# A change to a kernel

A Trainium2 kernel in raw Bass. Each change is traced through the code before it is run; then its result is given, and at the end why.

## The inputs

From the reference program:

~~~python
D_MODEL = 1024
BATCH = 1
SEQ = 512
DEPTH = 2
CHUNK = 64
EPS = 1e-6
GROUP_WIDTH = 256
N_MIXERS = 4
MIX_WIDTH = GROUP_WIDTH * N_MIXERS
SSD_HEADS = 4
SSD_HEAD_DIM = 64
SSD_INNER = SSD_HEADS * SSD_HEAD_DIM
SSD_GROUPS = 2
SSD_STATE = 64
SSD_CONV = 4
SSD_CONV_DIM = SSD_INNER + 2 * SSD_GROUPS * SSD_STATE
GDN_HEADS = 4
GDN_HEAD_DIM = 64
GDN_INNER = GDN_HEADS * GDN_HEAD_DIM
GDN_CONV = 4
GLA_HEADS = 4
GLA_KEY_DIM = 32
GLA_VAL_DIM = 64
GLA_KEY_WIDTH = GLA_HEADS * GLA_KEY_DIM
GLA_VAL_WIDTH = GLA_HEADS * GLA_VAL_DIM
GLA_GATE_RANK = 16
GLA_GATE_NORMALIZER = 16.0
DSA_HEADS = 4
DSA_HEAD_DIM = 64
IDX_HEADS = 8
IDX_DIM = 32
DSA_TOPK_MAX = 256
DSA_QBLOCK = 128
MEM_TOKENS = 256
MEM_HEADS = 4
MEM_HEAD_DIM = 64
MEM_WIDTH = MEM_HEADS * MEM_HEAD_DIM
PEER_HEADS = 8
PEER_NKEYS = 128
PEER_EXPERTS = PEER_NKEYS * PEER_NKEYS
PEER_QDIM = 128
PEER_TOPK = 16
PEER_BLOCK = 32
IN_WIDTH = sum(IN_SIZES)
kernel_name = "hybrid_chunk_causal_trunk"
~~~

The reference program's inputs, by name, type and shape:

~~~text
x: float32 [1, 512, 1024]
mem: float32 [1, 256, 1024]
mix_norm: float32 [2, 1024]
w_in: float32 [2, 1024, 3268]
ssd_conv_w: float32 [2, 4, 512]
ssd_conv_b: float32 [2, 512]
ssd_dt_bias: float32 [2, 4]
ssd_a_log: float32 [2, 4]
ssd_d: float32 [2, 4]
ssd_norm: float32 [2, 256]
gdn_conv_w: float32 [2, 4, 768]
gdn_a_log: float32 [2, 4]
gdn_dt_bias: float32 [2, 4]
gdn_norm: float32 [2, 64]
gla_w_gate: float32 [2, 16, 128]
gla_b_gate: float32 [2, 128]
gla_norm: float32 [2, 64]
dsa_q_norm: float32 [2, 64]
dsa_k_norm: float32 [2, 64]
idx_k_norm: float32 [2, 32]
w_out: float32 [2, 1024, 1024]
xattn_norm: float32 [2, 1024]
mem_norm: float32 [2, 1024]
xattn_wq: float32 [2, 1024, 256]
xattn_wk: float32 [2, 1024, 256]
xattn_wv: float32 [2, 1024, 256]
xattn_wo: float32 [2, 256, 1024]
xattn_q_norm: float32 [2, 64]
xattn_k_norm: float32 [2, 64]
ffn_norm: float32 [2, 1024]
peer_w_query: float32 [2, 1024, 1024]
peer_sub_keys: float32 [2, 8, 2, 128, 64]
peer_u: float32 [2, 16384, 1024]
peer_v: float32 [2, 16384, 1024]
~~~

## The kernel

This version passes the check below. Parts that the changes do not touch are left out, as marked.

~~~python
import numpy as np
import concourse.bass as bass
from concourse import mybir
f32 = mybir.dt.float32
u32 = mybir.dt.uint32
ALU = mybir.AluOpType
ACT = mybir.ActivationFunctionType
AX = mybir.AxisListType
P = 128
D, T, L = 1024, 512, 2
NT, ND = T // P, D // P
EPS = 1e-6
NEG = -1.0e30
TAKEN = -3.0e38
H, HD = 4, 64
MEM = 256
TOPK_KEYS = 128
PH, NK, PK, NE = 8, 128, 16, 16384
# ... lines 19 to 28 left out
TMW = 1460
class Columns:
    def __init__(self, widths):
        self.at, n = {}, 0
        for name, w in widths:
            self.at[name] = (n, w)
            n += w
        self.n = n
PAR = Columns([("mix_g", 8), ("xattn_g", 8), ("mem_g", 8), ("ffn_g", 8), ("conv_w", 40), ("conv_b", 10),
               ("gla_b", 1), ("dt_bias", 8), ("a_log", 8), ("ssd_d", 4), ("ssd_norm", 256),
               ("gdn_norm", 64), ("gla_norm", 64), ("q_norm", 64), ("k_norm", 64), ("ik_norm", 32),
               ("xq_norm", 64), ("xk_norm", 64), ("w_gate", 128), ("ffn_row", 1024)])
CON = Columns([("ident", 128), ("upper", 128), ("above", 128), ("ones", 128), ("neg4", 512),
               ("inv_mask", 7 * 128), ("gla_mask", 6 * 32), ("hm64", 2), ("hm32", 4), ("bd_ssd", 256),
               ("bd_gdn", 256), ("bd_gla", 256), ("bones", 128), ("eps", 1), ("one", 1), ("iota", 16),
               ("valid", 128), ("zero", 1), ("base", 2)])
M_X = 0
M_PAR = M_X + NT * D
M_CON = M_PAR + PAR.n
M_SMALL = M_CON + CON.n
M_TM = M_SMALL + 256
M_QK = M_TM + NT * TMW
M_IQ = M_QK + 2 * T
M_GLR = M_IQ + 2 * T
M_Y = M_GLR + T
M_RING = M_Y + NT * D
M_FM = M_RING
M_TMP = M_FM + 10 * T
M_CI = M_RING + NSLOT * SLOT
M_HT = M_CI + 10 * (T + 4)
M_WB = M_HT + ND * T
M_END = M_WB + ND * D
ARENA = 53100
STOP, LAYERS = None, L
def constants():
    c = np.zeros((P, CON.n), np.float32)
    i, j = np.arange(P)[:, None], np.arange(P)[None, :]
    def put(name, a):
        o, w = CON.at[name]
        c[:, o:o + w] = a
    put("ident", i == j)
    put("upper", i <= j)
    put("above", i > j)
    put("ones", 1)
    put("neg4", np.tile(np.where(i > j, NEG, 0.0), (1, 4)))
    put("inv_mask", np.concatenate([((i // (2 * b) == j // (2 * b)) & (i % (2 * b) < b) & (j % (2 * b) >= b))
                                    for b in (1, 2, 4, 8, 16, 32, 64)], 1))
    s, t = np.arange(P)[:, None] % 32, np.arange(32)[None, :]
    put("gla_mask", np.concatenate([((s // (2 * b) == t // (2 * b)) & (s % (2 * b) < b) & (t % (2 * b) >= b))
                                    for b in (16, 8, 4, 2, 1)] + [s == t], 1))
    put("hm64", i // 64 == np.arange(2)[None])
    put("hm32", i // 32 == np.arange(4)[None])
    k = np.arange(256)[None]
    put("bd_ssd", i // 64 == k // 128)
    put("bd_gdn", i // 64 == (k % 128) // 64)
    put("bd_gla", i // 32 == k // 64)
    put("bones", i // 64 == j // 64)
    put("eps", EPS)
    put("one", 1)
    put("iota", np.arange(16)[None])
    put("valid", np.where((i < 64) & (j >= 64), NEG, 0.0))
    put("base", np.array([[0, NE]]))
    return c
class Kernel:
    def __init__(self, nc, dram, marks):
        self.nc, self.dram, self.marks = nc, dram, marks
        self.arena = nc.alloc_sbuf_tensor("arena", [P, ARENA], f32)
        self.ps = nc.alloc_psum_tensor("ps", [P, 8, 512], f32)
        self.sems = []
        self.pe_done, self.act_done, self.dve_done, self.pool_done = (
            self.sem(n) for n in ("pe_done", "act_done", "dve_done", "pool_done"))
# ... lines 100 to 109 left out
    def mark(self, engine, name):
        return self.marks.get((engine, name), 1)
# ... lines 112 to 129 left out
        self.K, self.p, self.end = K, start, end
# ... lines 131 to 137 left out
        self.K, self.engine, self.eng = K, engine, eng
        self.done = {"pe": K.pe_done, "act": K.act_done, "dve": K.dve_done, "pool": K.pool_done}[engine]
    def inc(self, ins, name=None):
        ins.then_inc(self.done, 1)
        self.K.count[self.engine] += 1
        if name is not None:
            self.K.marks[(self.engine, name)] = self.K.count[self.engine]
    def own(self):
        self.eng.wait_ge(self.done, self.K.count[self.engine])
    def link(self, ins, name=None):
        self.inc(ins, name)
        self.own()
def bc(ap, axis, n):
    shape = list(ap.shape)
    shape.insert(axis, n)
    return ap.unsqueeze(axis).broadcast_to(shape)
def norm_transpose(K, tag, src, nt, gain, dst, xn, small, side=None):
# ... lines 155 to 157 left out
    with nc.Block() as block:
        @block.scalar
        def _(act):
# ... lines 161 to 166 left out
            for k in range(1, ND, 2):
                act.wait_ge(K.pe_done, K.mark("pe", (tag, k)))
                a.inc(nc.scalar.activation(dst[:, k, :], K.ps[:, k, 0:nt * P], ACT.Copy,
                                           scale=gain[:, k:k + 1]))
        @block.vector
        def _(dve):
# ... lines 173 to 176 left out
            v.link(nc.vector.reciprocal(rinv, rinv))
# ... lines 178 to 202 left out
def project(K, l, hT):
# ... lines 204 to 215 left out
    def evacuate(step, eng, copy, parity):
        for u, (n, j) in enumerate(units):
            if u % 2 != parity:
                continue
# ... lines 220 to 227 left out
    with nc.Block() as block:
# ... lines 229 to 256 left out
        def _(act):
            evacuate(Steps(K, "act", act), act, lambda o, i: nc.scalar.activation(o, i, ACT.Copy), 1)
# ... lines 259 to 286 left out
def gates(K, tmp):
# ... lines 288 to 294 left out
    with nc.Block() as block:
        @block.vector
        def _(dve):
            v = Steps(K, "dve", dve)
            bias = K.par("dt_bias")
            v.inc(nc.vector.tensor_tensor(xs[:, :, 0:4], tm[:, :, TM_DT:TM_DT + 4], bc(bias[:, 0:4], 1, NT), ALU.add))
            v.inc(nc.vector.tensor_tensor(xs[:, :, 4:8], tm[:, :, TM_A:TM_A + 4], bc(bias[:, 4:8], 1, NT), ALU.add),
# ... lines 302 to 307 left out
            v.inc(nc.vector.tensor_tensor(al, sp8, bc(nega, 1, NT), ALU.mult), "decays")
# ... lines 309 to 345 left out
def make_rh(K, v, grp, rh):
    nc = K.nc
    for c in range(NT):
        v.inc(nc.vector.tensor_tensor(rh[:, c, :].rearrange("p (h t) -> p h t", h=H),
                                      bc(K.al[:, c, 4 * grp:4 * grp + 4], 2, P), bc(K.con("upper"), 1, H), ALU.mult),
              ("rh", grp, c))
def head_expand(ap, width=HD):
    return bc(ap, 3, width)
def ssd(K, tmp):
# ... lines 355 to 365 left out
    hv = lambda a: a.rearrange("p c (h d) -> p c h d", h=H)
    with nc.Block() as block:
        @block.vector
        def _(dve):
# ... lines 370 to 377 left out
            for c in range(NT):
                dve.wait_ge(K.pe_done, K.mark("pe", ("ssd cb", c | 1)))
                dve.wait_ge(K.act_done, K.mark("act", ("ssd dec", c)))
                v.inc(nc.vector.tensor_tensor(
                    m[:, c, :].rearrange("p (g h t) -> p g h t", g=2, h=2),
                    dec[:, c, :].rearrange("p (g h t) -> p g h t", g=2, h=2),
                    bc(K.ps[:, 4 + c // 2, (c % 2) * 256:(c % 2) * 256 + 256].rearrange("p (g t) -> p g t", g=2), 2, 2),
# ... lines 385 to 387 left out
            v.link(nc.vector.tensor_tensor(stm, bank, bc(K.con("bd_ssd"), 1, NT), ALU.mult))
            v.link(nc.vector.tensor_copy(hs[:, 1, :], stm[:, 0, :]), ("ssd h", 1))
            for c in (1, 2):
                v.link(nc.vector.tensor_tensor(hv(hs)[:, c + 1, :, :], hv(hs)[:, c, :, :], bc(tot[:, c, :], 2, HD), ALU.mult))
# ... lines 392 to 395 left out
            v.inc(nc.vector.tensor_tensor(hv(o2), hv(xtm), bc(bc(K.par("ssd_d"), 1, NT), 3, HD), ALU.mult))
# ... lines 397 to 404 left out
            v.link(nc.vector.reciprocal(rinv, rinv))
# ... lines 406 to 409 left out
        def _(pe):
# ... lines 411 to 426 left out
            for c in range(NT):
# ... lines 428 to 430 left out
                for h in range(H):
                    last = nc.tensor.matmul(K.ps[:, c // 2, (c % 2) * 256 + h * HD:(c % 2) * 256 + h * HD + HD],
                                            m[:, c, h * P:(h + 1) * P], xd[:, c, h * HD:(h + 1) * HD], start=True, stop=True)
# ... lines 434 to 440 left out
        def _(act):
            a = Steps(K, "act", act)
            act.wait_ge(K.pe_done, K.mark("pe", "ssd transposes"))
            for i in range(2):
                a.inc(nc.scalar.activation(xtm[:, :, i * P:(i + 1) * P], K.ps[:, 4 + i, :].rearrange("p (c n) -> p c n", c=NT),
                                           ACT.Copy))
            a.inc(nc.scalar.activation(btm, K.ps[:, 6, :].rearrange("p (c n) -> p c n", c=NT), ACT.Copy), "ssd xtm")
# ... lines 448 to 458 left out
def gated_head_norm(K, v, dve, tag, o, o2, gate, ssq, rinv, norm, y):
    nc = K.nc
    h16 = lambda a: a.rearrange("p c (h d) -> p (c h) d", h=H)
    dve.wait_ge(K.act_done, K.mark("act", tag + "square"))
    v.link(nc.vector.tensor_reduce(ssq, h16(o2), AX.X, ALU.add))
    v.link(nc.vector.tensor_scalar(ssq, ssq, 1.0 / HD, EPS, ALU.mult, ALU.add), tag + "mean")
    dve.wait_ge(K.act_done, K.mark("act", tag + "root"))
    v.link(nc.vector.reciprocal(rinv, rinv))
    v.link(nc.vector.tensor_tensor(h16(o), h16(o), bc(rinv, 2, HD), ALU.mult))
    v.link(nc.vector.tensor_tensor(h16(o), h16(o), bc(norm, 1, NT * H), ALU.mult))
# ... lines 469 to 477 left out
def gdn(K, tmp):
# ... lines 479 to 501 left out
    hv = lambda a: a.rearrange("p c (h d) -> p c h d", h=H)
# ... lines 503 to 506 left out
    with nc.Block() as block:
        @block.vector
        def _(dve):
# ... lines 510 to 513 left out
            for i in range(2):
                v.inc(nc.vector.scalar_tensor_tensor(fm[:, 4 + i, :], fm[:, 4 + i, :], HD ** -0.5, n2[:, i, :], ALU.mult, ALU.mult))
# ... lines 516 to 525 left out
            for c in range(NT):
                dve.wait_ge(K.act_done, K.mark("act", ("gdn dec", c)))
                for i in range(2):
                    dve.wait_ge(K.pe_done, K.mark("pe", ("gdn kk", c, i)))
                    bank = (2 * c + i) % 8
                    v.inc(nc.vector.tensor_tensor(
                        atq[:, c, i, :, :].rearrange("p (k h) t -> p k h t", k=2),
                        K.ps[:, bank, :].rearrange("p (k h t) -> p k h t", k=2, h=2),
                        bc(dec[:, c, 256 * i:256 * i + 256].rearrange("p (h t) -> p h t", h=2), 1, 2), ALU.mult),
                        ("gdn atq", c, i))
            dve.wait_ge(K.pe_done, K.mark("pe", ("exponents", 1, NT - 1)))
            v.inc(nc.vector.tensor_copy(t_, bc(ident, 1, 16)))
            v.inc(nc.vector.tensor_copy(tt, bc(ident, 1, 16)))
            v.own()
            masks = K.con("inv_mask", 7, P)
            for lv in range(LEVELS):
                if lv:
                    dve.wait_ge(K.pe_done, K.mark("pe", ("gdn p1", lv - 1, 3)))
                for c in range(NT):
                    v.inc(nc.vector.tensor_tensor(
                        am[:, 4 * c:4 * c + 4, :].rearrange("p (i h) t -> p i h t", i=2), atq[:, c, :, 0:2, :],
                        bc(bc(masks[:, lv, :], 1, 2), 1, 2), ALU.mult), ("gdn am", lv, c))
# ... lines 548 to 570 left out
            for c in range(NT):
# ... lines 572 to 576 left out
                if c < NT - 1:
# ... lines 578 to 580 left out
                    else:
                        v.link(nc.vector.tensor_tensor(s1, K.ps[:, 3, 0:256], K.con("bd_gdn"), ALU.mult))
                        sh = s.rearrange("p (h d) -> p h d", h=H)
                        dve.wait_ge(K.pe_done, K.mark("pe", ("gdn qs", c)))
                        v.link(nc.vector.tensor_tensor(sh, sh, bc(tot[:, c, :], 2, HD), ALU.mult))
# ... lines 586 to 589 left out
                else:
                    dve.wait_ge(K.pe_done, K.mark("pe", ("gdn qk", c)))
                    v.link(nc.vector.tensor_tensor(hv(o)[:, c], K.ps[:, 1, 0:256].rearrange("p (h d) -> p h d", h=H),
                                                   bc(cum[:, c, :], 2, HD), ALU.mult))
# ... lines 594 to 597 left out
        def _(pe):
# ... lines 599 to 649 left out
            for c in range(NT):
                for h in range(H):
                    last = nc.tensor.matmul(K.ps[:, c // 2, (c % 2) * 256 + h * HD:(c % 2) * 256 + h * HD + HD], tt[:, 4 * c + h, :],
                                            vtm[:, c, h * HD:(h + 1) * HD], start=True, stop=True)
            p.inc(last, "gdn u")
            for c in range(NT):
                for h in range(H):
# ... lines 657 to 659 left out
            for c in range(NT):
# ... lines 661 to 677 left out
                for h in range(H):
                    last = nc.tensor.matmul(K.ps[:, 0, h * HD:(h + 1) * HD], atq[:, c, h // 2, 2 + h % 2, :],
                                            vnew[:, c, h * HD:(h + 1) * HD], start=True, stop=True)
# ... lines 681 to 684 left out
        def _(act):
            a = Steps(K, "act", act)
            act.wait_ge(K.pe_done, K.mark("pe", "gdn v tm"))
            for i in range(2):
                a.inc(nc.scalar.activation(vtm[:, :, i * P:(i + 1) * P], K.ps[:, 6 + i, :].rearrange("p (c n) -> p c n", c=NT), ACT.Copy),
# ... lines 690 to 702 left out
            for i in range(2):
                a.inc(nc.scalar.activation(ktm[:, :, i * P:(i + 1) * P], K.ps[:, 6 + i, :].rearrange("p (c n) -> p c n", c=NT), ACT.Copy),
                      "gdn tm")
            for lv in range(LEVELS):
                for g in range(4):
# ... lines 708 to 710 left out
                    a.inc(nc.scalar.activation(p1[:, 4 * g:4 * g + 4, :].rearrange("p m t -> p (m t)"), K.ps[:, g, :], ACT.Copy),
# ... lines 712 to 714 left out
def gla(K, tmp):
# ... lines 716 to 721 left out
    qm, qb, kb = tmp(H, T), tmp(2, H, T), tmp(2, T)
    acc, att = tmp(512), tmp(NT, H, P)
# ... lines 724 to 735 left out
    with nc.Block() as block:
        @block.vector
        def _(dve):
# ... lines 739 to 746 left out
            for h in range(H):
# ... lines 748 to 751 left out
            v.inc(nc.vector.tensor_tensor(kdf.rearrange("p (c t) -> p c t", c=NT), bc(glast, 2, P), gc3, ALU.subtract), "gla tail")
            def scaled(n):
# ... lines 754 to 756 left out
                if b:
                    dve.wait_ge(K.act_done, K.mark("act", ("gla e", n)))
                    v.inc(nc.vector.tensor_tensor(qb[:, n % 2], qm, bc(e[:, n % 2, :], 1, H), ALU.mult))
# ... lines 760 to 767 left out
            def collect(n):
                dve.wait_ge(K.pe_done, K.mark("pe", ("gla level", n)))
                if LV[n] == 64:
                    src = K.ps[0:64, 0:2, :].rearrange("p b (c x) -> p (b c) x", c=2).rearrange("p c (h t) -> p c h t", h=H)
                    v.inc(nc.vector.tensor_copy(att[0:64, :, :, 64:P], src), ("gla collected", n))
                elif LV[n] == 32:
                    for q in range(2):
                        rows = slice(64 * q, 64 * q + 32)
                        v.inc(nc.vector.tensor_copy(att[rows, :, :, 64 * q + 32:64 * q + 64],
                                                    K.ps[rows, 2 + q, :].rearrange("p (c h t) -> p c h t", c=NT, h=H)),
                              ("gla collected", n))
                else:
                    v.own()
                    v.inc(nc.vector.tensor_tensor(part.rearrange("p (x t) -> p x t", t=32), K.ps[:, mb(n), :].rearrange("p (x t) -> p x t", t=32),
                                                  bc(gmask[:, n - 2, :], 1, 16), ALU.mult), ("gla collected", n))
# ... lines 783 to 794 left out
            for m in range(4):
                rows = slice(32 * m, 32 * m + 32)
                v.inc(nc.vector.tensor_copy(att[rows, :, :, 32 * m:32 * m + 32],
                                            acc[rows, :].rearrange("p (c h t) -> p c h t", c=NT, h=H)), "gla att")
# ... lines 799 to 802 left out
            v.link(nc.vector.tensor_tensor(stt, K.ps[:, 6:8, :].rearrange("p b (c n) -> p (b c) n", c=2),
                                           bc(K.con("bd_gla"), 1, NT), ALU.mult))
# ... lines 805 to 812 left out
        def _(act):
# ... lines 814 to 825 left out
            a.inc(nc.scalar.activation(kdt, K.ps[:, 4, :].rearrange("p (c n) -> p c n", c=NT), ACT.Copy), "gla kd tm")
            gated_head_norm_act(K, a, act, "gla ", o, o2, tm[:, :, TM_R:TM_R + 256], gate, ssq, rinv)
        @block.tensor
        def _(pe):
# ... lines 830 to 869 left out
            for c in range(NT):
# ... lines 871 to 873 left out
                for h in range(H):
                    last = nc.tensor.matmul(K.ps[:, c // 2, base + h * HD:base + h * HD + HD], att[:, c, h, :],
                                            v_tm[:, c, h * HD:(h + 1) * HD], start=(c == 0), stop=True,
                                            skip_group_check=True)
            p.inc(last, "gla o")
def small_norm(K, v, dve, a_mark, name, ssq, rinv, width):
    nc = K.nc
    dve.wait_ge(K.act_done, K.mark("act", a_mark))
    v.link(nc.vector.tensor_scalar(ssq, ssq, 1.0 / width, EPS, ALU.mult, ALU.add), name + " mean")
    dve.wait_ge(K.act_done, K.mark("act", name + " root"))
    v.link(nc.vector.reciprocal(rinv, rinv))
def dsa(K, tmp, l):
    nc = K.nc
    tm = K.at(M_TM, NT, TMW)
    y = K.at(M_Y, NT, D)
    iq = K.at(M_IQ, 2, T)
    sq = tmp(NT, 384)
    ssq, rinv = tmp(NT, 6), tmp(NT, 6)
    kd2, ik4 = tmp(NT, P), tmp(NT, P)
    qf, km, ikm = tmp(2, T), tmp(2, T), tmp(4, T)
    iw = tmp(NT, 8)
    score, work, rl = tmp(T), tmp(T), tmp(2, T)
    m8, mb, sb = tmp(8), tmp(T), tmp(2, T)
    pr, mx, den, rden = tmp(2, T), tmp(2), tmp(16), tmp(16)
    pt = tmp(2, T)
    ident = K.con("ident")
    hm64, hm32 = K.con("hm64"), K.con("hm32")
    h4 = lambda a: a.rearrange("p (h d) -> p h d", h=H)
    q_tm, k_tm, ik_tm = tm[:, :, TM_Q:TM_Q + 256], tm[:, :, TM_K:TM_K + 64], tm[:, :, TM_IK:TM_IK + 32]
    v_tm = tm[:, :, TM_DV:TM_DV + 64]
    with nc.Block() as block:
        @block.sync
# ... lines 906 to 911 stand in the diff
            a.inc(nc.scalar.activation(sq[:, :, 0:320], tm[:, :, TM_Q:TM_Q + 320], ACT.Square))
            a.inc(nc.scalar.activation(sq[:, :, 320:352], ik_tm, ACT.Square), "dsa squares")
            act.wait_ge(K.dve_done, K.mark("dve", "dsa mean"))
            a.inc(nc.scalar.activation(rinv, ssq, ACT.Sqrt), "dsa root")
            act.wait_ge(K.pe_done, K.mark("pe", "dsa transposes"))
            for i in range(2):
                a.inc(nc.scalar.activation(qf[:, i, :], K.ps[:, i, :], ACT.Copy), "dsa q")
            for c in range(NT):
                w = (c + 1) * P
                for h in range(8):
                    n = 8 * c + h
                    act.wait_ge(K.pe_done, K.mark("pe", ("dsa index", n)))
                    if n >= 2:
                        act.wait_ge(K.dve_done, K.mark("dve", ("dsa weighed", n - 2)))
                    a.inc(nc.scalar.activation(rl[:, n % 2, 0:w], K.ps[:, n % 2, 0:w], ACT.Relu), ("dsa relu", n))
                for h in range(H):
                    n = 4 * c + h
                    act.wait_ge(K.dve_done, K.mark("dve", ("dsa max", n)))
                    if n >= 2:
# ... lines 931 to 940 stand in the diff
            dve.wait_ge(K.act_done, K.mark("act", "dsa squares"))
            for c in range(NT):
                v.inc(nc.vector.tensor_reduce(ssq[:, c, 0:5], sq[:, c, 0:320].rearrange("p (h d) -> p h d", d=HD), AX.X, ALU.add))
                v.inc(nc.vector.tensor_reduce(ssq[:, c, 5:6], sq[:, c, 320:352], AX.X, ALU.add))
            v.own()
            v.inc(nc.vector.tensor_scalar(ssq[:, :, 0:5], ssq[:, :, 0:5], 1.0 / HD, EPS, ALU.mult, ALU.add))
            v.link(nc.vector.tensor_scalar(ssq[:, :, 5:6], ssq[:, :, 5:6], 1.0 / 32, EPS, ALU.mult, ALU.add), "dsa mean")
            dve.wait_ge(K.act_done, K.mark("act", "dsa root"))
            v.link(nc.vector.reciprocal(rinv.rearrange("p a b -> p (a b)"), rinv.rearrange("p a b -> p (a b)")))
            for c in range(NT):
                v.inc(nc.vector.tensor_tensor(h4(q_tm[:, c, :]), h4(q_tm[:, c, :]), bc(rinv[:, c, 0:4], 2, HD), ALU.mult))
                v.inc(nc.vector.scalar_tensor_tensor(k_tm[:, c, :], k_tm[:, c, :], rinv[:, c, 4:5], K.par("k_norm"), ALU.mult, ALU.mult))
                v.inc(nc.vector.scalar_tensor_tensor(ik_tm[:, c, :], ik_tm[:, c, :], rinv[:, c, 5:6], K.par("ik_norm"), ALU.mult, ALU.mult))
            v.own()
            for c in range(NT):
                v.inc(nc.vector.tensor_tensor(h4(q_tm[:, c, :]), h4(q_tm[:, c, :]), bc(K.par("q_norm"), 1, H), ALU.mult))
                v.inc(nc.vector.tensor_copy(kd2[:, c, :].rearrange("p (r d) -> p r d", r=2), bc(k_tm[:, c, :], 1, 2)))
                v.inc(nc.vector.tensor_copy(ik4[:, c, :].rearrange("p (r d) -> p r d", r=4), bc(ik_tm[:, c, :], 1, 4)))
            v.inc(nc.vector.tensor_scalar(iw, tm[:, :, TM_IW:TM_IW + 8], 8 ** -0.5 * 32 ** -0.5, None, ALU.mult), "dsa rows")
            dve.wait_ge(K.pe_done, K.mark("pe", "dsa transposes"))
            for j in range(2):
                v.inc(nc.vector.tensor_scalar(km[:, j, :], K.ps[:, 2, :], hm64[:, j:j + 1], None, ALU.mult))
            for j in range(4):
                v.inc(nc.vector.tensor_scalar(ikm[:, j, :], K.ps[:, 3, :], hm32[:, j:j + 1], None, ALU.mult))
            K.marks[("dve", "dsa keys")] = K.count["dve"]
            v.own()
            for c in range(NT):
                w = (c + 1) * P
                if c:
                    for h in range(8):
                        n = 8 * c + h
                        dve.wait_ge(K.act_done, K.mark("act", ("dsa relu", n)))
                        if h == 0:
                            v.link(nc.vector.tensor_scalar(score[:, 0:w], rl[:, 0, 0:w], iw[:, c, 0:1], None, ALU.mult),
                                   ("dsa weighed", n))
                        else:
                            v.link(nc.vector.scalar_tensor_tensor(score[:, 0:w], rl[:, n % 2, 0:w], iw[:, c, h:h + 1], score[:, 0:w],
                                                                  ALU.mult, ALU.add), ("dsa weighed", n))
                    v.link(nc.vector.tensor_tensor(score[:, c * P:w], score[:, c * P:w], K.con("valid"), ALU.add))
                    for r in range(TOPK_KEYS // 8):
                        src = score if r == 0 else work
                        v.link(nc.vector.max(m8, src[:, 0:w]))
                        v.link(nc.vector.match_replace(work[:, 0:w], m8, src[:, 0:w], TAKEN))
                    v.link(nc.vector.tensor_scalar(mb[:, 0:w], work[:, 0:w], TAKEN / 2, NEG, ALU.is_gt, ALU.mult))
                    v.link(nc.vector.tensor_tensor(mb[:, c * P:w], mb[:, c * P:w], K.con("valid"), ALU.add))
                else:
                    for h in range(8):
                        K.marks[("dve", ("dsa weighed", h))] = K.count["dve"]
                    v.link(nc.vector.tensor_copy(mb[:, 0:P], K.con("valid")))
                for h in range(H):
                    n = 4 * c + h
                    dve.wait_ge(K.pe_done, K.mark("pe", ("dsa scores", n)))
                    if n >= 2:
                        dve.wait_ge(K.act_done, K.mark("act", ("dsa exp", n - 2)))
                    v.link(nc.vector.scalar_tensor_tensor(sb[:, n % 2, 0:w], K.ps[:, 2 + n % 2, 0:w], HD ** -0.5, mb[:, 0:w],
                                                          ALU.mult, ALU.add), ("dsa biased", n))
                    v.inc(nc.vector.tensor_reduce(mx[:, n % 2:n % 2 + 1], sb[:, n % 2, 0:w], AX.X, ALU.max, negate=True),
                          ("dsa max", n))
                for h in range(H):
                    n = 4 * c + h
                    if h == 0:
                        dve.wait_ge(K.act_done, K.mark("act", ("dsa exp", n + 3)))
                        v.link(nc.vector.reciprocal(rden[:, n:n + 4], den[:, n:n + 4]))
# ... lines 1004 to 1017 stand in the diff
            for k in range(c + 1):
                last = nc.tensor.matmul(K.ps[:, 6 + c % 2, h * HD:(h + 1) * HD], pt[:, n % 2, k * P:(k + 1) * P], v_tm[:, k, :],
                                        start=(k == 0), stop=(k == c))
            p.inc(last, ("dsa pv", n))
        @block.tensor
        def _(pe):
            p = Steps(K, "pe", pe)
            pe.wait_ge(K.dve_done, K.mark("dve", "dsa rows"))
            for i in range(4):
                for c in range(NT):
                    src = (q_tm[:, c, 0:P], q_tm[:, c, P:256], kd2[:, c, :], ik4[:, c, :])[i]
                    last = nc.tensor.transpose(K.ps[:, i, c * P:(c + 1) * P], src, ident)
            p.inc(last, "dsa transposes")
            pe.wait_ge(K.act_done, K.mark("act", "dsa q"))
            pe.wait_ge(K.dve_done, K.mark("dve", "dsa keys"))
            for c in range(NT):
                w = (c + 1) * P
                for h in range(8):
                    n = 8 * c + h
                    if n >= 2:
                        pe.wait_ge(K.act_done, K.mark("act", ("dsa relu", n - 2)))
                    p.inc(nc.tensor.matmul(K.ps[:, n % 2, 0:w], iq[:, h // 4, c * P:(c + 1) * P], ikm[:, h % 4, 0:w],
                                           start=True, stop=True), ("dsa index", n))
                for h in range(H):
                    n = 4 * c + h
                    if n >= 2:
# ... lines 1044 to 1052 stand in the diff
    with nc.Block() as block:
        @block.sync
        def _(sp):
            for i, name in enumerate(("xattn_wq", "xattn_wk", "xattn_wv")):
                sp.dma_start(K.at(M_RING + 2048 * i, ND, 256),
                             K.dram[name][bass.ds(l, 1), :, :].rearrange("a (k p) n -> p (a k) n", p=P)).then_inc(K.xw_sem, 16)
            sp.dma_start(K.at(M_RING + 6144, 2, D),
                         K.dram["xattn_wo"][bass.ds(l, 1), :, :].rearrange("a (k p) n -> p (a k) n", p=P)).then_inc(K.xw_sem, 16)
            sp.dma_start(K.at(M_CI, 2, D), K.dram["mem"][0].rearrange("(c p) d -> p c d", p=P)).then_inc(K.mem_sem, 16)
            sp.wait_ge(K.mem_sem, 16)
            sp.wait_ge(K.xw_sem, 64)
        @block.tensor
        def _(pe):
            p = Steps(K, "pe", pe)
            for k in range(ND):
                for c in range(NT):
                    last = nc.tensor.transpose(K.ps[:, k, c * P:(c + 1) * P], y[:, c, k * P:(k + 1) * P], K.con("ident"))
                p.inc(last, ("y transposed", k))
            pe.wait_ge(K.w_sem, 16)
            pe.wait_ge(K.act_done, K.mark("act", ("yT", 7)))
            pe.wait_ge(K.dve_done, K.mark("dve", ("yT", 6)))
            for c in range(NT):
                for n in range(2):
                    for k in range(ND):
                        last = nc.tensor.matmul(K.ps[:, 2 * c + n, :], yT[:, k, c * P:(c + 1) * P], w[:, k, n * 512:(n + 1) * 512],
                                                start=(k == 0), stop=(k == ND - 1))
                    p.inc(last, ("out", 2 * c + n))
        @block.scalar
        def _(act):
            a = Steps(K, "act", act)
            for k in range(1, ND, 2):
                act.wait_ge(K.pe_done, K.mark("pe", ("y transposed", k)))
                a.inc(nc.scalar.activation(yT[:, k, :], K.ps[:, k, :], ACT.Copy), ("yT", k))
# ... lines 1086 to 1090 left out
                v.inc(nc.vector.tensor_copy(yT[:, k, :], K.ps[:, k, :]), ("yT", k))
            for c in range(NT):
                for n in range(2):
                    dve.wait_ge(K.pe_done, K.mark("pe", ("out", 2 * c + n)))
                    xs = x[:, c, n * 512:(n + 1) * 512]
                    v.inc(nc.vector.tensor_tensor(xs, xs, K.ps[:, 2 * c + n, :], ALU.add))
def cross_attention(K, l, hT, mT, tmp):
    nc = K.nc
    x = K.at(M_X, NT, D)
    wq, wk, wv = (K.at(M_RING + 2048 * i, ND, 256) for i in range(3))
    wo = K.at(M_RING + 6144, 2, D)
    qkv = tmp(8, 256)
    sq = tmp(6, 256)
    ssq, rinv = tmp(24), tmp(24)
    qf, kf, km = tmp(2, T), tmp(2, MEM), tmp(2, 2, MEM)
    mx, den, rden = tmp(2), tmp(16), tmp(16)
    tmp = Temps(K, M_Y, M_RING)
    pr, pt = tmp(2, MEM), tmp(2, MEM)
    o, of = tmp(NT, 256), tmp(2, T)
    ident, hm64 = K.con("ident"), K.con("hm64")
    hd = lambda a: a.rearrange("p c (h d) -> p (c h) d", h=H)
    with nc.Block() as block:
        @block.sync
        def _(sp):
            sp.dma_start(K.at(M_WB, ND, D), K.dram["peer_wq"][bass.ds(l, 1), :, :].rearrange("a (k p) n -> p (a k) n", p=P)
                         ).then_inc(K.w_sem, 16)
        def score(pe, p, n):
            c, h = n // H, n % H
            if n >= 2:
# ... lines 1120 to 1136 stand in the diff
            p.inc(last, ("x pv", n))
        @block.tensor
        def _(pe):
            p = Steps(K, "pe", pe)
            for u in range(8):
                for k in range(ND):
                    if u < 4:
                        lhs, rhs = hT[:, k, u * P:(u + 1) * P], wq[:, k, :]
                    else:
                        lhs, rhs = mT[:, k, (u % 2) * P:(u % 2) * P + P], (wk if u < 6 else wv)[:, k, :]
                    last = nc.tensor.matmul(K.ps[:, u, 0:256], lhs, rhs, start=(k == 0), stop=(k == ND - 1))
                p.inc(last, ("x qkv", u))
            pe.wait_ge(K.dve_done, K.mark("dve", "x normed"))
            for i in range(2):
                for c in range(NT):
                    last = nc.tensor.transpose(K.ps[:, i, c * P:(c + 1) * P], qkv[:, c, i * P:(i + 1) * P], ident)
            for i in range(2):
                for c in range(2):
                    last = nc.tensor.transpose(K.ps[:, 2, (2 * i + c) * P:(2 * i + c + 1) * P], qkv[:, 4 + c, i * P:(i + 1) * P], ident)
# ... lines 1156 to 1167 stand in the diff
            p.inc(last, "x o transposes")
            pe.wait_ge(K.act_done, K.mark("act", "x of"))
            for c in range(NT):
                for n in range(2):
                    for k in range(2):
# ... lines 1173 to 1178 stand in the diff
            for u in range(8):
                act.wait_ge(K.pe_done, K.mark("pe", ("x qkv", u)))
                a.inc(nc.scalar.activation(qkv[:, u, :], K.ps[:, u, 0:256], ACT.Copy), "x v")
                if u < 6:
                    a.inc(nc.scalar.activation(sq[:, u, :], K.ps[:, u, 0:256], ACT.Square), "x squares")
            act.wait_ge(K.dve_done, K.mark("dve", "x mean"))
            a.inc(nc.scalar.activation(rinv, ssq, ACT.Sqrt), "x root")
            act.wait_ge(K.pe_done, K.mark("pe", "x transposes"))
            for i in range(2):
                a.inc(nc.scalar.activation(qf[:, i, :], K.ps[:, i, :], ACT.Copy), "x q")
            for n in range(16):
                act.wait_ge(K.dve_done, K.mark("dve", ("x max", n)))
                if n >= 2:
# ... lines 1192 to 1201 stand in the diff
        @block.vector
        def _(dve):
            v = Steps(K, "dve", dve)
            dve.wait_ge(K.act_done, K.mark("act", "x squares"))
            v.link(nc.vector.tensor_reduce(ssq, hd(sq), AX.X, ALU.add))
            v.link(nc.vector.tensor_scalar(ssq, ssq, 1.0 / HD, EPS, ALU.mult, ALU.add), "x mean")
            dve.wait_ge(K.act_done, K.mark("act", "x root"))
            v.link(nc.vector.reciprocal(rinv, rinv))
            v.link(nc.vector.tensor_tensor(hd(qkv[:, 0:6, :]), hd(qkv[:, 0:6, :]), bc(rinv, 2, HD), ALU.mult))
            v.inc(nc.vector.tensor_tensor(hd(qkv[:, 0:4, :]), hd(qkv[:, 0:4, :]), bc(K.par("xq_norm"), 1, 16), ALU.mult))
            v.inc(nc.vector.tensor_tensor(hd(qkv[:, 4:6, :]), hd(qkv[:, 4:6, :]), bc(K.par("xk_norm"), 1, 8), ALU.mult), "x normed")
            dve.wait_ge(K.pe_done, K.mark("pe", "x transposes"))
# ... lines 1214 to 1234 stand in the diff
                v.inc(nc.vector.tensor_tensor(xs, xs, K.ps[:, u, :], ALU.add))
M_PEER = M_TM
RING_U, RING_V = 8, 16
def peer_queries(K, l, hT, qT, scores, skb):
    nc = K.nc
    w = K.at(M_WB, ND, D)
    with nc.Block() as block:
        @block.tensor
        def _(pe):
            p = Steps(K, "pe", pe)
            pe.wait_ge(K.w_sem, 32)
            for h in range(PH):
                for k in range(ND):
                    last = nc.tensor.matmul(K.ps[:, h, :], w[:, k, h * P:(h + 1) * P], hT[:, k, :], start=(k == 0), stop=(k == ND - 1))
                p.inc(last, ("query", h))
            pe.wait_ge(K.sk_sem, 16)
            for n in range(NT * PH):
                c, h = n // PH, n % PH
                if n < PH:
                    pe.wait_ge(K.act_done, K.mark("act", ("query", h)))
                if n >= 8:
                    pe.wait_ge(K.dve_done, K.mark("dve", ("scored", n - 8)))
                p.inc(nc.tensor.matmul(K.ps[:, n % 8, 0:256], qT[:, h, c * P:(c + 1) * P], skb[:, h, :], start=True, stop=True),
                      ("scored", n))
        @block.scalar
        def _(act):
            a = Steps(K, "act", act)
            for h in range(PH):
                act.wait_ge(K.pe_done, K.mark("pe", ("query", h)))
                a.inc(nc.scalar.activation(qT[:, h, :], K.ps[:, h, :], ACT.Copy), ("query", h))
# ... lines 1265 to 1280 left out
def select_experts(K, v, dve, sc, S, idx, gate):
# ... lines 1282 to 1292 left out
    v.link(nc.vector.tensor_tensor(cand.rearrange("p (a b) -> p a b", a=PK), bc(s1[:, 0, :], 2, PK), bc(s1[:, 1, :], 1, PK), ALU.add))
# ... lines 1294 to 1303 left out
    for a in range(2):
        v.inc(nc.vector.tensor_tensor(S.hot[:, a], bc(S.pf[:, a, :], 2, PK), bc(K.con("iota"), 1, PK), ALU.is_equal))
    v.own()
    for a in range(2):
        v.inc(nc.vector.tensor_tensor(S.hot[:, a], S.hot[:, a], bc(S.if1[:, a, :], 1, PK), ALU.mult))
# ... lines 1309 to 1316 left out
        self.K, self.dve, self.n = K, dve, 0
    def inc(self, ins, name=None):
        ins.then_inc(self.K.chain, 1)
        self.n += 1
    def own(self):
        self.dve.wait_ge(self.K.chain, self.n)
    def link(self, ins, name=None):
        self.inc(ins)
        self.own()
# ... lines 1326 to 1328 left out
def peer(K, l, scores, h3, tmp):
# ... lines 1330 to 1339 left out
    gate, negm, ex, den = ([tmp(w) for _ in range(2)] for w in (PK, 1, PK, 1))
    coef = [tmp(PK) for _ in range(2)]
    sc = tmp(256)
    rden, dots, gl = tmp(1), tmp(PK), tmp(PK)
# ... lines 1344 to 1348 left out
    with nc.Block() as block:
        @block.vector
        def _(dve):
# ... lines 1352 to 1357 left out
            with dve.Fori(0, NT) as c:
                with dve.Fori(0, PAIRS) as hp:
                    turn = c * PAIRS + hp
                    lv = LoopSteps(K, dve)
                    for par in range(2):
# ... lines 1363 to 1369 left out
                        lv.link(nc.vector.reciprocal(rden, den[par]))
                        dve.wait_ge(K.gelu_done, turn * 2 + par + 1)
                        nc.vector.scalar_tensor_tensor(coef[par], gl, rden, ex[par], ALU.mult, ALU.mult).then_inc(K.coef_done, 1)
# ... lines 1373 to 1399 left out
        def _(act):
            with act.Fori(0, NT) as c:
                with act.Fori(0, PAIRS) as hp:
                    turn = c * PAIRS + hp
                    for par in range(2):
                        act.wait_ge(K.selected, turn * 2 + par + 1)
                        nc.scalar.activation(ex[par], gate[par], ACT.Exp, bias=negm[par], accum_out=den[par]).then_inc(K.soft_done, 1)
# ... lines 1407 to 1409 left out
                        for k in range(PK):
                            g = par * PK + k
                            act.wait_ge(K.v_free, turn * 2 * PK + RING_V + g - 3)
                            nc.scalar.activation(diag[k % 4], K.con("ident"), ACT.Copy, scale=coef[par][:, k:k + 1]
                                                 ).then_inc(K.diag_done, 1)
                act.wait_ge(K.v_free, c * PH * PK + RING_V + PH * PK)
                nc.scalar.activation(x[:, bass.ds(c, 1), :].rearrange("p a d -> p (a d)"),
                                     K.ps[:, 0:2, :].rearrange("p b n -> p (b n)"), ACT.Copy).then_inc(K.x_written, 1)
# ... lines 1418 to 1437 left out
def program(nc, dram, marks):
    K = Kernel(nc, dram, marks)
    K.ring_sem = [K.sem(f"ring{i}") for i in range(NSLOT)]
    K.w_sem, K.xw_sem, K.mem_sem, K.sk_sem, K.par_sem = (K.sem(n) for n in ("w_in_place", "xattn_w", "mem_in", "subkeys", "params"))
    K.u_free, K.v_free, K.selected, K.soft_done, K.gelu_done = (
        K.sem(n) for n in ("u_free", "v_free", "selected", "soft_done", "gelu_done"))
    K.coef_done, K.diag_done, K.x_written, K.chain, K.tick = (
        K.sem(n) for n in ("coef_done", "diag_done", "x_written", "chain", "tick"))
    K.u_arrived = [nc.alloc_semaphore(f"u_arrived{i}") for i in range(RING_U)]
    K.v_arrived = [nc.alloc_semaphore(f"v_arrived{i}") for i in range(RING_V)]
    io = nc.alloc_semaphore("io")
    x = K.at(M_X, NT, D)
    K.sp8, K.al = K.at(M_SMALL, NT, 8), K.at(M_SMALL + 32, NT, 8)
    K.exc, K.beta = K.at(M_SMALL + 64, 3, NT, 8), K.at(M_SMALL + 160, NT, 4)
    K.row_base = K.at(M_SMALL + 176, 1)
    K.gk = K.at(M_GLR, T)
# ... lines 1454 to 1461 left out
    def layer(l):
# ... lines 1463 to 1477 left out
        if STOP == "y":
            return yv
        out_projection(K, l, hT)
        if STOP == "out":
            return x
        mT = K.at(M_TM, ND, MEM)
# ... lines 1484 to 1487 left out
        if STOP == "xattn":
# ... lines 1489 to 1498 left out
        if STOP == "peer":
# ... lines 1500 to 1502 left out
    with nc.Fori(0, LAYERS) as l:
# ... lines 1504 to 1512 left out
def layouts(a):
    def rows(v):
        return np.broadcast_to(v[:, None, :], (L, P, v.shape[1]))
    def cols(v, n):
        return v.reshape(L, n, P).transpose(0, 2, 1)
    w_in = a["w_in"].reshape(L, ND, P, -1)
    packed = np.concatenate([w_in[:, :, :, c0:c0 + w].transpose(0, 2, 1, 3).reshape(L, P, ND * w) for c0, w, _, _ in SEGS], 2)
    conv_w = np.concatenate([a["ssd_conv_w"], a["gdn_conv_w"]], 2)
    conv_w = conv_w.reshape(L, 4, 10, P).transpose(0, 3, 2, 1).reshape(L, P, 40)
    zeros = np.zeros((L, 768), np.float32)
    conv_b = cols(np.concatenate([a["ssd_conv_b"], zeros], 1), 10)
    w_gate = np.concatenate([a["gla_w_gate"], np.zeros((L, P - 16, P), np.float32)], 1)
# ... lines 1525 to 1530 left out
    assert params.shape == (L, P, PAR.n)
    sk = a["peer_sub_keys"].transpose(0, 2, 4, 1, 3)
    sub_keys = np.zeros((L, P, PH, 2 * NK), np.float32)
    for half in range(2):
        sub_keys[:, 64 * half:64 * half + 64, :, NK * half:NK * half + NK] = sk[:, half]
    return {"x": a["x"], "mem": a["mem"], "constants": constants(), "params": np.ascontiguousarray(params),
            "w_in": np.ascontiguousarray(packed), "w_out": a["w_out"], "xattn_wq": a["xattn_wq"], "xattn_wk": a["xattn_wk"],
            "xattn_wv": a["xattn_wv"], "xattn_wo": a["xattn_wo"], "peer_wq": a["peer_w_query"], "sub_keys": sub_keys,
            "peer_u": a["peer_u"].reshape(L * NE, D), "peer_v": a["peer_v"].reshape(L * NE, D)}
# ... lines 1540 to 1555 left out
~~~

## The check

Each version is built for the chip and then run in the instruction-level simulator with its race detector on. The run must end, and the outputs must be finite and agree with the reference within bounds. A version can fail by a data race, a semaphore race, a deadlock, NaN or inf, wrong values, a read of memory that it has not written, or a refusal by the build. The simulator fills memory that was never written with NaN and refuses most reads of bytes that still belong to an earlier tile. The race detector takes semaphore waits and drains, with what follows from them, as order. Queue order serves between TensorE's matmuls and transposes, except in the row-tile case below; on another engine it does not order a compute instruction's write after an earlier compute instruction's read, whatever the distance. It also counts as data races, when nothing orders them, two engines on one PSUM bank and 32-partition quadrant, reads included; two matmuls from different row tiles of one tiling mode into one bank and quadrant; and two Pool instructions in which different Q7 cores both read or both write the same 16 partitions, the cores being counted from each operand's start partition. A wait on an engine's compute instruction covers its earlier compute instructions. Most reads of SBUF or PSUM bytes last written under another tensor's name are refused, padding included.

## Change 1, to the kernel above

~~~diff
--- before.py
+++ after.py
@@ -906,6 +906,12 @@
         def _(sp):
             sp.dma_start(K.at(M_WB, ND, D), K.dram["w_out"][bass.ds(l, 1), :, :].rearrange("a (k p) n -> p (a k) n", p=P)
                          ).then_inc(K.w_sem, 16)
+        def copy_pt(act, a, n):
+            w = (n // H + 1) * P
+            act.wait_ge(K.pe_done, K.mark("pe", ("dsa pt", n)))
+            if n >= 2:
+                act.wait_ge(K.pe_done, K.mark("pe", ("dsa pv", n - 2)))
+            a.inc(nc.scalar.activation(pt[:, n % 2, 0:w], K.ps[:, 4 + n % 2, 0:w], ACT.Copy), ("dsa pt", n))
         @block.scalar
         def _(act):
             a = Steps(K, "act", act)
@@ -931,10 +937,9 @@
                         act.wait_ge(K.pe_done, K.mark("pe", ("dsa pt", n - 2)))
                     a.inc(nc.scalar.activation(pr[:, n % 2, 0:w], sb[:, n % 2, 0:w], ACT.Exp, bias=mx[:, n % 2:n % 2 + 1],
                                                accum_out=den[:, n:n + 1]), ("dsa exp", n))
-                    act.wait_ge(K.pe_done, K.mark("pe", ("dsa pt", n)))
-                    if n >= 2:
-                        act.wait_ge(K.pe_done, K.mark("pe", ("dsa pv", n - 2)))
-                    a.inc(nc.scalar.activation(pt[:, n % 2, 0:w], K.ps[:, 4 + n % 2, 0:w], ACT.Copy), ("dsa pt", n))
+                    if h:
+                        copy_pt(act, a, n - 1)
+                copy_pt(act, a, 4 * c + 3)
         @block.vector
         def _(dve):
             v = Steps(K, "dve", dve)
@@ -1004,14 +1009,16 @@
                     dve.wait_ge(K.pe_done, K.mark("pe", ("dsa pv", 4 * c + 3)))
                     v.inc(nc.vector.tensor_scalar(y[:, c, 768 + h * HD:768 + (h + 1) * HD], K.ps[:, 6 + c % 2, h * HD:(h + 1) * HD],
                                                   rden[:, n:n + 1], None, ALU.mult), ("dsa y", n))
-        def attend(pe, p, c, h):
-            n = 4 * c + h
+        def transpose(pe, p, n):
+            c = n // H
             pe.wait_ge(K.act_done, K.mark("act", ("dsa exp", n)))
             if n >= 2:
                 pe.wait_ge(K.act_done, K.mark("act", ("dsa pt", n - 2)))
             for k in range(c + 1):
                 last = nc.tensor.transpose(K.ps[:, 4 + n % 2, k * P:(k + 1) * P], pr[:, n % 2, k * P:(k + 1) * P], ident)
             p.inc(last, ("dsa pt", n))
+        def weigh(pe, p, n):
+            c, h = n // H, n % H
             pe.wait_ge(K.act_done, K.mark("act", ("dsa pt", n)))
             if c >= 2:
                 pe.wait_ge(K.dve_done, K.mark("dve", ("dsa y", 4 * (c - 2) + 3)))
@@ -1044,9 +1051,13 @@
                         pe.wait_ge(K.dve_done, K.mark("dve", ("dsa biased", n - 2)))
                     p.inc(nc.tensor.matmul(K.ps[:, 2 + n % 2, 0:w], qf[:, h // 2, c * P:(c + 1) * P], km[:, h % 2, 0:w],
                                            start=True, stop=True), ("dsa scores", n))
-                    if h:
-                        attend(pe, p, c, h - 1)
-                attend(pe, p, c, H - 1)
+                    if h >= 1:
+                        transpose(pe, p, n - 1)
+                    if h >= 2:
+                        weigh(pe, p, n - 2)
+                transpose(pe, p, 4 * c + 3)
+                weigh(pe, p, 4 * c + 2)
+                weigh(pe, p, 4 * c + 3)
 def out_projection(K, l, yT):
     nc = K.nc
     x, y, w = K.at(M_X, NT, D), K.at(M_Y, NT, D), K.at(M_WB, ND, D)
@@ -1120,17 +1131,18 @@
                 pe.wait_ge(K.act_done, K.mark("act", ("x exp", n - 2)))
             p.inc(nc.tensor.matmul(K.ps[:, 2 + n % 2, 0:MEM], qf[:, h // 2, c * P:(c + 1) * P], km[:, h // 2, h % 2, :],
                                    start=True, stop=True), ("x scores", n))
-        def attend(pe, p, n):
-            c, h = n // H, n % H
+        def transpose(pe, p, n):
             pe.wait_ge(K.act_done, K.mark("act", ("x exp", n)))
             if n >= 2:
                 pe.wait_ge(K.act_done, K.mark("act", ("x pt", n - 2)))
             for k in range(2):
                 last = nc.tensor.transpose(K.ps[:, 4 + n % 2, k * P:(k + 1) * P], pr[:, n % 2, k * P:(k + 1) * P], ident)
             p.inc(last, ("x pt", n))
+        def weigh(pe, p, n):
+            c, h = n // H, n % H
             pe.wait_ge(K.act_done, K.mark("act", ("x pt", n)))
             if c >= 2:
-                pe.wait_ge(K.dve_done, K.mark("dve", ("x o", 4 * (c - 2) + 3)))
+                pe.wait_ge(K.dve_done, K.mark("dve", ("x o", c - 2)))
             for k in range(2):
                 last = nc.tensor.matmul(K.ps[:, 6 + c % 2, h * HD:(h + 1) * HD], pt[:, n % 2, k * P:(k + 1) * P],
                                         qkv[:, 6 + k, h * HD:(h + 1) * HD], start=(k == 0), stop=(k == 1))
@@ -1156,12 +1168,14 @@
             p.inc(last, "x transposes")
             pe.wait_ge(K.act_done, K.mark("act", "x q"))
             pe.wait_ge(K.dve_done, K.mark("dve", "x keys"))
-            for n in range(16):
-                score(pe, p, n)
-                if n:
-                    attend(pe, p, n - 1)
-            attend(pe, p, 15)
-            pe.wait_ge(K.dve_done, K.mark("dve", ("x o", 15)))
+            for n in range(18):
+                if n < 16:
+                    score(pe, p, n)
+                if 1 <= n < 17:
+                    transpose(pe, p, n - 1)
+                if n >= 2:
+                    weigh(pe, p, n - 2)
+            pe.wait_ge(K.dve_done, K.mark("dve", ("x o", NT - 1)))
             for i in range(2):
                 for c in range(NT):
                     last = nc.tensor.transpose(K.ps[:, i, c * P:(c + 1) * P], o[:, c, i * P:(i + 1) * P], ident)
@@ -1173,6 +1187,11 @@
                         last = nc.tensor.matmul(K.ps[:, 2 * c + n, :], of[:, k, c * P:(c + 1) * P], wo[:, k, n * 512:(n + 1) * 512],
                                                 start=(k == 0), stop=(k == 1))
                     p.inc(last, ("x out", 2 * c + n))
+        def copy_pt(act, a, n):
+            act.wait_ge(K.pe_done, K.mark("pe", ("x pt", n)))
+            if n >= 2:
+                act.wait_ge(K.pe_done, K.mark("pe", ("x pv", n - 2)))
+            a.inc(nc.scalar.activation(pt[:, n % 2, :], K.ps[:, 4 + n % 2, 0:MEM], ACT.Copy), ("x pt", n))
         @block.scalar
         def _(act):
             a = Steps(K, "act", act)
@@ -1192,10 +1211,9 @@
                     act.wait_ge(K.pe_done, K.mark("pe", ("x pt", n - 2)))
                 a.inc(nc.scalar.activation(pr[:, n % 2, :], K.ps[:, 2 + n % 2, 0:MEM], ACT.Exp, bias=mx[:, n % 2:n % 2 + 1],
                                            scale=HD ** -0.5, accum_out=den[:, n:n + 1]), ("x exp", n))
-                act.wait_ge(K.pe_done, K.mark("pe", ("x pt", n)))
-                if n >= 2:
-                    act.wait_ge(K.pe_done, K.mark("pe", ("x pv", n - 2)))
-                a.inc(nc.scalar.activation(pt[:, n % 2, :], K.ps[:, 4 + n % 2, 0:MEM], ACT.Copy), ("x pt", n))
+                if n:
+                    copy_pt(act, a, n - 1)
+            copy_pt(act, a, 15)
             act.wait_ge(K.pe_done, K.mark("pe", "x o transposes"))
             for i in range(2):
                 a.inc(nc.scalar.activation(of[:, i, :], K.ps[:, i, :], ACT.Copy), "x of")
@@ -1214,21 +1232,21 @@
             for j in range(2):
                 v.inc(nc.vector.tensor_scalar(km[:, :, j, :], K.ps[:, 2, :].rearrange("p (i n) -> p i n", i=2), hm64[:, j:j + 1], None,
                                               ALU.mult), "x keys")
-            for c in range(NT):
-                for h in range(H):
-                    n = 4 * c + h
+            for c in range(NT + 1):
+                for n in range(4 * c, 4 * c + 4 if c < NT else 0):
                     dve.wait_ge(K.pe_done, K.mark("pe", ("x scores", n)))
                     if n >= 2:
                         dve.wait_ge(K.act_done, K.mark("act", ("x exp", n - 2)))
                     v.link(nc.vector.tensor_reduce(mx[:, n % 2:n % 2 + 1], K.ps[:, 2 + n % 2, 0:MEM], AX.X, ALU.max, negate=True))
                     v.inc(nc.vector.tensor_scalar(mx[:, n % 2:n % 2 + 1], mx[:, n % 2:n % 2 + 1], HD ** -0.5, None, ALU.mult), ("x max", n))
-                dve.wait_ge(K.act_done, K.mark("act", ("x exp", n)))
-                v.link(nc.vector.reciprocal(rden[:, n - 3:n + 1], den[:, n - 3:n + 1]))
-                for h in range(H):
-                    n = 4 * c + h
-                    dve.wait_ge(K.pe_done, K.mark("pe", ("x pv", 4 * c + 3)))
-                    v.inc(nc.vector.tensor_scalar(o[:, c, h * HD:(h + 1) * HD], K.ps[:, 6 + c % 2, h * HD:(h + 1) * HD], rden[:, n:n + 1], None,
-                                                  ALU.mult), ("x o", n))
+                if c == 0:
+                    continue
+                n = 4 * c - 4
+                dve.wait_ge(K.act_done, K.mark("act", ("x exp", n + 3)))
+                v.link(nc.vector.reciprocal(rden[:, n:n + 4], den[:, n:n + 4]))
+                dve.wait_ge(K.pe_done, K.mark("pe", ("x pv", n + 3)))
+                v.inc(nc.vector.tensor_tensor(hd(o[:, c - 1:c, :]), hd(K.ps[:, 6 + (c - 1) % 2:7 + (c - 1) % 2, 0:256]),
+                                              bc(rden[:, n:n + 4], 2, HD), ALU.mult), ("x o", c - 1))
             for u in range(8):
                 dve.wait_ge(K.pe_done, K.mark("pe", ("x out", u)))
                 xs = x[:, u // 2, (u % 2) * 512:(u % 2) * 512 + 512]
~~~

### Trace

1. The diff, hunk by hunk.
 - dsa, ACT helper `copy_pt`: copies PSUM bank 4+n%2 into `pt[:, n%2]`, with waits on pe `("dsa pt", n)` and `("dsa pv", n-2)`.
 - dsa, ACT body: the copy of n-1 now follows `exp` n; the copy of 4c+3 ends the chunk.
 - dsa, PE: `attend` is split into `transpose` (banks 4/5) and `weigh` (banks 6/7).
 - dsa, PE loop: score n, transpose n-1, weigh n-2, with the tail drained per chunk.
 - cross, PE: same split; the `x o` mark is now keyed by chunk.
 - cross, PE loop: `range(18)`, no drain between chunks; final wait on `("x o", NT - 1)`.
 - cross, ACT: `copy_pt` one step late, the last one after the loop.
 - cross, DVE: maxima of chunk c come before the output of chunk c-1; four `tensor_scalar` become one `tensor_tensor` with `bc(rden)`.

2. dsa ACT `copy_pt`. Its waits are the three removed lines moved whole, so no wait is lost. Does `exp` n lose an order that the earlier copy gave? `exp` n writes `pr[:, n%2]`, last read by transpose n-2, and `act.wait_ge(K.pe_done, K.mark("pe", ("dsa pt", n - 2)))` remains in front of it. It reads `sb` and `mx` after the wait on `("dsa max", n)`. The copy writes `pt[:, n%2]`, last read by weigh n-2, covered by the wait on `("dsa pv", n - 2)`. For n=4 the waits are max 4, transpose 2; copy 4 waits transpose 4 and pv 2. Every operand is ordered.

3. dsa PE order, by hand. Chunk 0: score 0; score 1, transpose 0; score 2, transpose 1, weigh 0; score 3, transpose 2, weigh 1; transpose 3, weigh 2, weigh 3. ACT: exp 0; exp 1, copy 0; exp 2, copy 1; exp 3, copy 2; copy 3.
 Can the two wait on each other? Weigh 0 needs copy 0, which sits behind exp 1; exp 1 needs max 1 and so score 1, issued two PE steps earlier. Transpose 2 needs exp 2 and copy 0. Exp 2 needs transpose 0. Weigh 1 needs copy 1, behind exp 2, needing score 2, already issued. Exp 3 needs transpose 1 and max 3, hence score 3, issued before weigh 1. Tail: transpose 3 needs exp 3 and copy 1; weigh 2 needs copy 2, needing transpose 2 and pv 0; weigh 3 needs copy 3, needing transpose 3 and pv 1, both issued earlier. No cycle appears.

4. dsa with DVE. `biased` n waits exp n-2; score n waits `biased` n-2. For n=3: score 3 needs biased 1, which has only an n<2 path. For n=4, biased 4 needs exp 2, finished in chunk 0. DVE outputs of chunk 0 wait exp 3 and pv 3, both reached without anything from chunk 1. A middle trip, n=8: weigh 8 waits `("dsa y", 3)`, and DVE emits chunk 0's `y` before chunk 1's maxima. The last trip, n=15: weigh 15 waits y 7 and copy 15. Closed.

5. dsa banks. Transpose n writes bank 4+n%2 after the wait on act `("dsa pt", n-2)`, the last reader; ACT's copy n-1 is in the other bank. Weigh writes bank 6+c%2 while DVE may read only the other parity, since the same parity is guarded by `dsa y` of c-2. Scores use banks 2/3, reads by DVE guarded by `biased` n-2. The Trainium skill (PSUM) says an access pair collides per bank and quadrant, and every such pair here is in different banks or ordered.
 Does splitting the calls break accumulation, since a start flag clears the whole bank's written bits on the quadrants? Each weigh issues k=0..c consecutively with nothing between them in its bank, and transposes go to banks 4/5. No two groups in one bank are open together.

6. cross PE and ACT. Trip n=2: score 2 (waits exp 0), transpose 1 (exp 1), weigh 0 (copy 0). ACT: exp 0, exp 1, copy 0, exp 2 (max 2, transpose 0), copy 1. Copy 0 needs exp 1, needing score 1: issued. Trip n=10: score 10 needs exp 8; transpose 9 needs exp 9 and copy 7; weigh 8 needs copy 8 and `("x o", 0)`. Trip n=16: transpose 15, weigh 14; n=17: weigh 15 needs copy 15, issued after the ACT loop and needing transpose 15 and pv 13. Each prerequisite is issued earlier.

7. cross DVE delay. DVE order: max 0-3; max 4-7, o chunk 0; max 8-11, o chunk 1; max 12-15, o chunk 2; then for c=4 `range(16, 0)` is empty and o chunk 3 follows.
 Does a delayed output starve PE? x o 0 needs pv 3, weighed at trip 5; trip 5 needs exp 4, hence max 4, already passed. Max 8 comes after x o 0; score 8 is at trip 8, past trip 5. Of the outputs, weigh 8 at trip 10 needs x o 0 only. Weigh 12 at trip 14 needs x o 1, which follows max 11 and pv 7 (trip 9). x o 2 needs pv 11 (trip 13), max 12-15 before it need score 15 (trip 15); score 15 needs exp 13, and weigh 13 at trip 15 needs copy 13 and x o 1. Closed, with x o 3 last, needing pv 15 at trip 17.

8. cross memory. `mx[n%2]` is rewritten after exp n-2, still waited. Bank 2+n%2: DVE reads it, ACT reads after `x max`, PE rewrites after exp n-2, so the same-bank reads are ordered. `den` for chunk c-1 is complete at the exp n+3 wait; `rden` slots n..n+3 are written with `link` before use. Chunk 0's bank 6 is read by DVE while PE may weigh chunk 1 in bank 7; chunk 2 waits x o 0. Reads of `o` by the final transposes wait `("x o", 3)`, whose count covers all four instructions.
 Final banks: `x out` overwrites 2..7 after `x of`; ACT's last copy precedes it, and DVE's last read of banks 6/7 precedes the final transposes. Nothing remains unguarded.

9. New operand. `hd(o[:, c-1:c, :])` is [128,4,64]; `K.ps[:, 6+..:7+.., 0:256]` is [128,1,256], viewed as [128,4,64]; `bc(rden[:, n:n+4], 2, HD)` is [128,4,64]. One input is PSUM and one SBUF, legal for VectorE; output is SBUF. Head h takes `rden[n+h]`, matching the old scalar for each 64 columns.
 Would merging the bank dimension with heads be wrong? The bank step is 512 against a row of 256, but its count is 1, so the address is the bank's start plus 64h+d for every element. Whether the view helper minds the unequal step is in no printed line; the elements themselves are determined.

10. Names and marks. `transpose` and `weigh` are defined before the tensor body and `copy_pt` before the scalar body. All printed users of `("x o", ...)` use 0..3: weigh uses c-2 in {0,1}, the final wait uses 3. A stale key would fall to default 1 through `marks.get`, but no printed line asks for key 15. The left-out lines of `Steps` do not bear on this.

11. Forecast. No fault was found in waits, banks or accumulation. The riskiest access is weigh of chunk 2 into bank 6 while the delayed DVE output of chunk 0 reads it; `pe.wait_ge(K.dve_done, K.mark("dve", ("x o", c - 2)))` closes it. The residual doubt is the merged one-bank view. A pass is expected.

Verdict before the run: it passes the check (chance of passing: 87 in 100).

### Result

The version passed the check.

## Why change 1 passed

A near version deadlocked:

~~~text
DeadlockException: Deadlock detected!
simulate(): machine quiescent with 9 timeline(s) still parked — deadlock:
  Core 0: PE waits for ACT, ACT waits for DVE, DVE waits for PE.
  The program has branches, so an instruction said to be still to come may never run.
  Core 0: PE is stuck at I-3753 (EventSemaphore, just before kernel.py:1139): act_done (Sem101) is 245 and must be >= 246. ACT I-131 (Activation, kernel.py:163) adds 1 on each pass of its loop, and ACT is stuck in that loop at I-3940; 271 more instructions would add to it.
[cut]
~~~

From that version to this one (the hunks that bear on the fault; 3 others are left out):

~~~diff
--- before.py
+++ after.py
@@ -1233,7 +1233,6 @@
                 v.inc(nc.vector.tensor_scalar(km[:, :, j, :], K.ps[:, 2, :].rearrange("p (i n) -> p i n", i=2), hm64[:, j:j + 1], None,
                                               ALU.mult), "x keys")
-            for c in range(NT):
-                for h in range(H):
-                    n = 4 * c + h
+            for c in range(NT + 1):
+                for n in range(4 * c, 4 * c + 4 if c < NT else 0):
                     dve.wait_ge(K.pe_done, K.mark("pe", ("x scores", n)))
                     if n >= 2:
@@ -1241,11 +1240,12 @@
                     v.link(nc.vector.tensor_reduce(mx[:, n % 2:n % 2 + 1], K.ps[:, 2 + n % 2, 0:MEM], AX.X, ALU.max, negate=True))
                     v.inc(nc.vector.tensor_scalar(mx[:, n % 2:n % 2 + 1], mx[:, n % 2:n % 2 + 1], HD ** -0.5, None, ALU.mult), ("x max", n))
-                dve.wait_ge(K.act_done, K.mark("act", ("x exp", n)))
-                v.link(nc.vector.reciprocal(rden[:, n - 3:n + 1], den[:, n - 3:n + 1]))
-                for h in range(H):
-                    n = 4 * c + h
-                    dve.wait_ge(K.pe_done, K.mark("pe", ("x pv", 4 * c + 3)))
-                    v.inc(nc.vector.tensor_scalar(o[:, c, h * HD:(h + 1) * HD], K.ps[:, 6 + c % 2, h * HD:(h + 1) * HD], rden[:, n:n + 1], None,
-                                                  ALU.mult), ("x o", n))
+                if c == 0:
+                    continue
+                n = 4 * c - 4
+                dve.wait_ge(K.act_done, K.mark("act", ("x exp", n + 3)))
+                v.link(nc.vector.reciprocal(rden[:, n:n + 4], den[:, n:n + 4]))
+                dve.wait_ge(K.pe_done, K.mark("pe", ("x pv", n + 3)))
+                v.inc(nc.vector.tensor_tensor(hd(o[:, c - 1:c, :]), hd(K.ps[:, 6 + (c - 1) % 2:7 + (c - 1) % 2, 0:256]),
+                                              bc(rden[:, n:n + 4], 2, HD), ALU.mult), ("x o", c - 1))
             for u in range(8):
                 dve.wait_ge(K.pe_done, K.mark("pe", ("x out", u)))
~~~

The place that could most easily break is the cross-attention hand-over between chunks. PE now weighs score n-2 after transposing n-1, so pv 3 is issued on trip 5, behind transpose 4, which waits `("x exp", 4)`. ACT's exp 4 waits `("x max", 4)`.

In the near version DVE finished each chunk before starting the next: it waited `("x pv", 4 * c + 3)` for c=0, that is pv 3, ahead of max 4. That closes PE transpose 4, ACT exp 4, DVE max 4, PE pv 3. The message fits: "PE waits for ACT, ACT waits for DVE, DVE waits for PE", with PE held just before the transpose line of `transpose` and `act_done` one short (245 against 246). The message does not name n; chunk 0's end is the likely place, since the same cycle is met there first.

The passing version runs `for c in range(NT + 1)`, takes the maxima of chunk c first and only then waits `("x pv", n + 3)` with `n = 4 * c - 4`. Max 4 to 7 thus precede the wait on pv 3. The dsa part needs no such delay, because PE drains `weigh(pe, p, 4 * c + 3)` within the chunk. The deciding rule, that each engine's queue issues in order and blocks at a wait, is shown by the code and the message.

On a chip. No chip run of this version is shown, and a pass in the simulator leaves that open.

The trace in hindsight. Step 7 decided it: "trip 5 needs exp 4, hence max 4, already passed" is exactly the edge whose absence hung the near version.

Two small slips, neither carrying the finding. Step 3: "issued two PE steps earlier"; by its own list, score 1 stands four steps before weigh 0 (transpose 0, score 2 and transpose 1 lie between). Step 8: "`x out` overwrites 2..7"; `2 * c + n` covers banks 0 to 7, and banks 0 and 1 are held by the wait on `"x of"`.

Step 9 left open whether the view helper accepts the one-bank slice with its unequal step; the pass settles that it builds and gives right values in the simulator.

To carry over. When matmuls are software-pipelined across a chunk boundary, check that the engine consuming a chunk's last result is not first in its queue ahead of work the delayed matmul itself depends on.
